# Token-major sums of squares for the norm factors, page-index setup by mask and fold, and one product moved to the Vector engine

A Trainium2 kernel in Tile, reviewed for correctness before it was run.

## The reference

~~~python
import math
import jax
import jax.numpy as jnp
from jax import lax
import numpy as np
D_MODEL = 1024
BATCH = 1
SEQ = 512
DEPTH = 2
DEC_BATCH = 8
DEC_SEQ = 8
PAST_LEN = 2048
PAGE_SIZE = 128
N_META = 16
D_FF = 2816
SSD_HEADS = 8
SSD_HEAD_DIM = 64
SSD_INNER = SSD_HEADS * SSD_HEAD_DIM
SSD_GROUPS = 2
SSD_STATE = 64
SSD_CONV = 4
SSD_CONV_DIM = SSD_INNER + 2 * SSD_GROUPS * SSD_STATE
CHUNK = 128
SB_HEADS = 8
SB_HEAD_DIM = 64
SB_WIDTH = SB_HEADS * SB_HEAD_DIM
BLOCK_Q = 128
D_MIX = SSD_INNER + SB_WIDTH
IN_COLS = SSD_INNER + SSD_CONV_DIM + SSD_HEADS + 3 * SB_WIDTH
EPS = 1e-6
kernel_name = 'hymba_ssd_stickbreaking_macaron_step'
def rms_norm(x, g):
    xf = x.astype(jnp.float32)
    y = xf * lax.rsqrt(jnp.mean(xf * xf, axis=-1, keepdims=True) + EPS)
    return (y * g.astype(jnp.float32)).astype(x.dtype)
def swiglu(h, w_gu, w_down):
    g, u = jnp.split(h @ w_gu, 2, axis=-1)
    return (jax.nn.silu(g) * u) @ w_down
def causal_conv(u, buf, w, b):
    L = u.shape[1]
    up = jnp.concatenate([buf.astype(u.dtype), u], axis=1)
    acc = up[:, 0:L] * w[0]
    for j in range(1, SSD_CONV):
        acc = acc + up[:, j:j + L] * w[j]
    return jax.nn.silu(acc + b), up[:, L:]
def ssd_scan(x, dt, A, Bm, Cm, h0):
    b, L, nh, p = x.shape
    n = Bm.shape[-1]
    Q = CHUNK if L % CHUNK == 0 else L
    c = L // Q
    x = x.reshape(b, c, Q, nh, p)
    dt = dt.reshape(b, c, Q, nh)
    Bm = Bm.reshape(b, c, Q, nh, n)
    Cm = Cm.reshape(b, c, Q, nh, n)
    cs = jnp.cumsum(dt * A, axis=2)
    xdt = x * dt[..., None]
    seg = cs[:, :, :, None, :] - cs[:, :, None, :, :]
    causal = jnp.tril(jnp.ones((Q, Q), dtype=bool))[None, None, :, :, None]
    decay = jnp.exp(jnp.where(causal, seg, -jnp.inf))
    scores = jnp.einsum('bcthn,bcshn->bctsh', Cm, Bm) * decay
    y_diag = jnp.einsum('bctsh,bcshp->bcthp', scores, xdt)
    to_end = jnp.exp(cs[:, :, -1:, :] - cs)
    states = jnp.einsum('bcshn,bcsh,bcshp->bchpn', Bm, to_end, xdt)
    chunk_decay = jnp.exp(cs[:, :, -1, :])
    def step(h_prev, inp):
        st, dec = inp
        return h_prev * dec[..., None, None] + st, h_prev
    h_last, h_prev = lax.scan(step, h0, (jnp.moveaxis(states, 1, 0), jnp.moveaxis(chunk_decay, 1, 0)))
    h_prev = jnp.moveaxis(h_prev, 0, 1)
    y_off = jnp.einsum('bcthn,bcth,bchpn->bcthp', Cm, jnp.exp(cs), h_prev)
    return (y_diag + y_off).reshape(b, L, nh, p), h_last
def sb_block(q, start, k, v, key_valid, bias):
    qlen, klen = q.shape[1], k.shape[1]
    z = jnp.einsum('bqhd,bkhd->bhqk', q, k).astype(jnp.float32) * (SB_HEAD_DIM ** -0.5)
    z = z + bias.astype(jnp.float32)[None, :, None, None]
    qpos = start + jnp.arange(qlen)
    kpos = jnp.arange(klen)
    allowed = (kpos[None, :] < qpos[:, None]) & key_valid[None, :]
    log_stay = jnp.where(allowed, jax.nn.log_sigmoid(-z), 0.0)
    log_after = lax.cumsum(log_stay, axis=3, reverse=True) - log_stay
    w = jnp.where(allowed, jnp.exp(jax.nn.log_sigmoid(z) + log_after), 0.0)
    return jnp.einsum('bhqk,bkhd->bqhd', w.astype(v.dtype), v)
def mixer(h, lp, conv_buf, ssm_h0, k_past, v_past, front_pad):
    b, L, _ = h.shape
    f32 = jnp.float32
    sizes = (SSD_INNER, SSD_CONV_DIM, SSD_HEADS, SB_WIDTH, SB_WIDTH, SB_WIDTH)
    z, xbc, dt_raw, q, k, v = jnp.split(h @ lp['w_in'], np.cumsum(sizes)[:-1].tolist(), axis=-1)
    xbc_c, new_conv = causal_conv(xbc, conv_buf, lp['conv_w'], lp['conv_b'])
    xs, Bm, Cm = jnp.split(xbc_c, [SSD_INNER, SSD_INNER + SSD_GROUPS * SSD_STATE], axis=-1)
    hpg = SSD_HEADS // SSD_GROUPS
    xs = xs.reshape(b, L, SSD_HEADS, SSD_HEAD_DIM).astype(f32)
    Bm = jnp.repeat(Bm.reshape(b, L, SSD_GROUPS, SSD_STATE), hpg, axis=2).astype(f32)
    Cm = jnp.repeat(Cm.reshape(b, L, SSD_GROUPS, SSD_STATE), hpg, axis=2).astype(f32)
    dt = jax.nn.softplus(dt_raw.astype(f32) + lp['dt_bias'].astype(f32))
    A = -jnp.exp(lp['A_log'].astype(f32))
    def padf(a):
        return jnp.pad(a, [(0, 0), (front_pad, 0)] + [(0, 0)] * (a.ndim - 2))
    y, h_last = ssd_scan(padf(xs), padf(dt), A, padf(Bm), padf(Cm), ssm_h0.astype(f32))
    y = y[:, front_pad:] + lp['D_skip'].astype(f32)[:, None] * xs
    y = y.reshape(b, L, SSD_INNER) * jax.nn.silu(z.astype(f32))
    yg = y.reshape(b, L, SSD_GROUPS, SSD_INNER // SSD_GROUPS)
    yg = yg * lax.rsqrt(jnp.mean(yg * yg, axis=-1, keepdims=True) + EPS)
    y_ssd = (yg.reshape(b, L, SSD_INNER) * lp['ssd_norm'].astype(f32)).astype(h.dtype)
    q = rms_norm(q.reshape(b, L, SB_HEADS, SB_HEAD_DIM), lp['q_norm'])
    k = rms_norm(k.reshape(b, L, SB_HEADS, SB_HEAD_DIM), lp['k_norm'])
    v = v.reshape(b, L, SB_HEADS, SB_HEAD_DIM)
    bias = lp['sb_bias']
    if k_past is None:
        P = front_pad + L
        pad4 = ((0, 0), (front_pad, 0), (0, 0), (0, 0))
        qp, kp, vp = jnp.pad(q, pad4), jnp.pad(k, pad4), jnp.pad(v, pad4)
        valid = jnp.arange(P) >= front_pad
        nb = P // BLOCK_Q
        q_blocks = jnp.moveaxis(qp.reshape(b, nb, BLOCK_Q, SB_HEADS, SB_HEAD_DIM), 1, 0)
        starts = jnp.arange(nb) * BLOCK_Q
        o = lax.map(lambda a: sb_block(a[0], a[1], kp, vp, valid, bias), (q_blocks, starts))
        o = jnp.moveaxis(o, 0, 1).reshape(b, P, SB_HEADS, SB_HEAD_DIM)[:, front_pad:]
    else:
        k_all = jnp.concatenate([k_past.astype(k.dtype), k], axis=1)
        v_all = jnp.concatenate([v_past.astype(v.dtype), v], axis=1)
        valid = jnp.ones((k_all.shape[1],), dtype=bool)
        o = sb_block(q, k_past.shape[1], k_all, v_all, valid, bias)
    y_sb = rms_norm(o.reshape(b, L, SB_WIDTH), lp['sb_out_norm'])
    out = jnp.concatenate([y_ssd, y_sb], axis=-1) @ lp['w_out']
    return out, new_conv, h_last, k, v
def layer(x, lp, conv_buf, ssm_h0, k_past, v_past, front_pad):
    x = x + 0.5 * swiglu(rms_norm(x, lp['norm_ffn1']), lp['ffn1_w_gu'], lp['ffn1_w_down'])
    m, new_conv, h_last, k, v = mixer(rms_norm(x, lp['norm_mix']), lp, conv_buf, ssm_h0, k_past, v_past, front_pad)
    x = x + m
    x = x + 0.5 * swiglu(rms_norm(x, lp['norm_ffn2']), lp['ffn2_w_gu'], lp['ffn2_w_down'])
    return x, new_conv, h_last, k, v
def setup_inputs(seed: int = 0) -> dict:
    key = jax.random.key(seed)
    ks = iter(jax.random.split(key, 32))
    f32 = jnp.float32
    n_pages = PAST_LEN // PAGE_SIZE
    n_phys = (5 * DEC_BATCH * n_pages + 3) // 4
    def nrm(shape, scale):
        return scale * jax.random.normal(next(ks), shape, f32)
    def gain(shape):
        return 1.0 + nrm(shape, 0.02)
    x_prompt = nrm((BATCH, SEQ, D_MODEL), 1.0)
    x_sample = nrm((DEC_BATCH, DEC_SEQ, D_MODEL), 1.0)
    cache_k = nrm((DEPTH, n_phys, PAGE_SIZE, SB_HEADS, SB_HEAD_DIM), 1.0)
    cache_v = nrm((DEPTH, n_phys, PAGE_SIZE, SB_HEADS, SB_HEAD_DIM), 1.0)
    state_ssm = nrm((DEPTH, DEC_BATCH, SSD_HEADS, SSD_HEAD_DIM, SSD_STATE), 0.1)
    state_conv = nrm((DEPTH, DEC_BATCH, SSD_CONV - 1, SSD_CONV_DIM), 1.0)
    page_table = jax.random.permutation(next(ks), n_phys)[:DEC_BATCH * n_pages].reshape(DEC_BATCH, n_pages).astype(jnp.int32)
    meta_tokens = nrm((N_META, D_MODEL), 1.0)
    norm_ffn1 = gain((DEPTH, D_MODEL))
    ffn1_w_gu = nrm((DEPTH, D_MODEL, 2 * D_FF), D_MODEL ** -0.5)
    ffn1_w_down = nrm((DEPTH, D_FF, D_MODEL), D_FF ** -0.5)
    norm_mix = gain((DEPTH, D_MODEL))
    w_in = nrm((DEPTH, D_MODEL, IN_COLS), D_MODEL ** -0.5)
    conv_w = nrm((DEPTH, SSD_CONV, SSD_CONV_DIM), SSD_CONV ** -0.5)
    conv_b = nrm((DEPTH, SSD_CONV_DIM), 0.02)
    dt0 = jnp.exp(jax.random.uniform(next(ks), (DEPTH, SSD_HEADS), f32, math.log(1e-3), math.log(1e-1)))
    dt_bias = dt0 + jnp.log(-jnp.expm1(-dt0))
    A_log = jnp.log(jax.random.uniform(next(ks), (DEPTH, SSD_HEADS), f32, 1.0, 16.0))
    D_skip = gain((DEPTH, SSD_HEADS))
    ssd_norm = gain((DEPTH, SSD_INNER))
    q_norm = gain((DEPTH, SB_HEAD_DIM))
    k_norm = gain((DEPTH, SB_HEAD_DIM))
    sb_bias = jax.random.uniform(next(ks), (DEPTH, SB_HEADS), f32, -7.0, -5.0)
    sb_out_norm = gain((DEPTH, SB_WIDTH))
    w_out = nrm((DEPTH, D_MIX, D_MODEL), (2 * DEPTH * D_MIX) ** -0.5)
    norm_ffn2 = gain((DEPTH, D_MODEL))
    ffn2_w_gu = nrm((DEPTH, D_MODEL, 2 * D_FF), D_MODEL ** -0.5)
    ffn2_w_down = nrm((DEPTH, D_FF, D_MODEL), D_FF ** -0.5)
    return {'x_prompt': x_prompt, 'x_sample': x_sample, 'cache_k': cache_k, 'cache_v': cache_v,
            'state_ssm': state_ssm, 'state_conv': state_conv, 'page_table': page_table,
            'meta_tokens': meta_tokens, 'norm_ffn1': norm_ffn1, 'ffn1_w_gu': ffn1_w_gu,
            'ffn1_w_down': ffn1_w_down, 'norm_mix': norm_mix, 'w_in': w_in, 'conv_w': conv_w,
            'conv_b': conv_b, 'dt_bias': dt_bias, 'A_log': A_log, 'D_skip': D_skip,
            'ssd_norm': ssd_norm, 'q_norm': q_norm, 'k_norm': k_norm, 'sb_bias': sb_bias,
            'sb_out_norm': sb_out_norm, 'w_out': w_out, 'norm_ffn2': norm_ffn2,
            'ffn2_w_gu': ffn2_w_gu, 'ffn2_w_down': ffn2_w_down}
def reference(x_prompt, x_sample, cache_k, cache_v, state_ssm, state_conv, page_table, meta_tokens,
              norm_ffn1, ffn1_w_gu, ffn1_w_down, norm_mix, w_in, conv_w, conv_b, dt_bias, A_log,
              D_skip, ssd_norm, q_norm, k_norm, sb_bias, sb_out_norm, w_out, norm_ffn2, ffn2_w_gu,
              ffn2_w_down):
    params = {'norm_ffn1': norm_ffn1, 'ffn1_w_gu': ffn1_w_gu, 'ffn1_w_down': ffn1_w_down,
              'norm_mix': norm_mix, 'w_in': w_in, 'conv_w': conv_w, 'conv_b': conv_b,
              'dt_bias': dt_bias, 'A_log': A_log, 'D_skip': D_skip, 'ssd_norm': ssd_norm,
              'q_norm': q_norm, 'k_norm': k_norm, 'sb_bias': sb_bias, 'sb_out_norm': sb_out_norm,
              'w_out': w_out, 'norm_ffn2': norm_ffn2, 'ffn2_w_gu': ffn2_w_gu,
              'ffn2_w_down': ffn2_w_down}
    bp = x_prompt.shape[0]
    db = x_sample.shape[0]
    meta = jnp.broadcast_to(meta_tokens[None].astype(x_prompt.dtype), (bp, N_META, D_MODEL))
    xp = jnp.concatenate([meta, x_prompt], axis=1)
    front_pad = (-xp.shape[1]) % CHUNK
    xs = x_sample
    kp_l, vp_l, sp_l, cp_l, ks_l, vs_l, ss_l, cs_l = [], [], [], [], [], [], [], []
    for l in range(DEPTH):
        lp = {name: arr[l] for name, arr in params.items()}
        conv0 = jnp.zeros((bp, SSD_CONV - 1, SSD_CONV_DIM), xp.dtype)
        ssm0 = jnp.zeros((bp, SSD_HEADS, SSD_HEAD_DIM, SSD_STATE), jnp.float32)
        xp, c_p, s_p, k_p, v_p = layer(xp, lp, conv0, ssm0, None, None, front_pad)
        k_past = cache_k[l][page_table].reshape(db, -1, SB_HEADS, SB_HEAD_DIM)
        v_past = cache_v[l][page_table].reshape(db, -1, SB_HEADS, SB_HEAD_DIM)
        xs, c_s, s_s, k_s, v_s = layer(xs, lp, state_conv[l], state_ssm[l], k_past, v_past, 0)
        kp_l.append(k_p); vp_l.append(v_p); sp_l.append(s_p); cp_l.append(c_p)
        ks_l.append(k_s); vs_l.append(v_s); ss_l.append(s_s); cs_l.append(c_s)
    y_prompt = xp[:, N_META:]
    return (y_prompt, xs, jnp.stack(kp_l), jnp.stack(vp_l), jnp.stack(sp_l), jnp.stack(cp_l),
            jnp.stack(ks_l), jnp.stack(vs_l), jnp.stack(ss_l), jnp.stack(cs_l))
_drawn_inputs = setup_inputs
def setup_inputs(seed=0):
    import zlib
    import numpy as np
    out = dict(_drawn_inputs(seed))
    spreads = {}
    factors = {'norm_ffn1': 3.367,
     'D_skip': 49.191,
     'ssd_norm': 19.392,
     'q_norm': 6.533,
     'k_norm': 2.89,
     'sb_out_norm': 20.272,
     'norm_ffn2': 5.226}
    for name, (base, spread) in spreads.items():
        noise = np.random.default_rng([zlib.crc32(name.encode()), seed]).standard_normal(out[name].shape)
        drawn = base * np.exp(spread * noise) if base else spread * noise
        out[name] = jnp.asarray(drawn.astype(out[name].dtype))
    for name, factor in factors.items():
        out[name] = (out[name] * factor).astype(out[name].dtype)
    return out
~~~

## The kernel before

This version passed the check below.

Parts that the change does not touch are left out, as marked.

~~~python
from contextlib import ExitStack, contextmanager, nullcontext
import numpy as np
import concourse.bass as bass
import concourse.tile as tile
from concourse import mybir
F32 = mybir.dt.float32
F32R = mybir.dt.float32r
BF16 = mybir.dt.bfloat16
I32 = mybir.dt.int32
AF = mybir.ActivationFunctionType
ALU = mybir.AluOpType
PSUM = bass.MemoryType.PSUM
DRAM = bass.MemoryType.DRAM
D = 1024
KD = 8
DFF = 2816
NTOK = 592
NPHYS = 160
BIG = -30000.0
FAR = -1e20
CHUNKS = [(0, 16), (16, 128), (144, 128), (272, 128), (400, 128), (528, 64)]
def const_arrays():
    p = np.arange(128)
    f = np.float32
    a32 = np.arange(32)
    c = {}
    c["ident"] = np.eye(128)
    c["ones"] = np.ones((128, 1))
    c["half"] = p[:, None] // 64 == np.arange(32)[None, :]
    o8 = np.zeros((128, 64))
    q64 = np.arange(64)
    same = q64[:, None] // 8 == q64[None, :] // 8
    o8[:64] = same
    c["one8"] = o8
    c["srep"] = p[:, None] % 32 == p[None, :] % 32
    a16 = np.arange(16)[None, :]
    c["sel16"] = (p[:, None] % 8 == a16 % 8) & (p[:, None] // 32 % 2 == a16 // 8)
    c["mko"] = ((p[:, None] // 8) % 4 == np.arange(4)[None, :])
    sm = np.zeros((128, 8))
    sm[:64] = q64[:, None] // 8 == np.arange(8)[None, :]
    c["seqm"] = sm
    dsel = np.zeros((128, 8))
    for h in range(8):
        dsel[h, h] = 1.0
        dsel[32 + h, h] = 1.0
    c["dsel"] = dsel
    c["koff"] = ((p % 8) * 16)[:, None]
    c["voff"] = ((p % 32) * 4)[:, None]
    c["kt16"] = np.broadcast_to(np.arange(16)[None, :], (128, 16))
    return {k: np.ascontiguousarray(v.reshape(128, -1)).astype(f) for k, v in c.items()}
def mask_arrays():
    p = np.arange(128)
    q64 = np.arange(64)
    same = q64[:, None] // 8 == q64[None, :] // 8
    m = {}
    m["id"] = np.eye(128)
    m["ns"] = np.where(p[None, :] < p[:, None], 0.0, FAR)
    m["nd"] = np.where(p[:, None] <= p[None, :], 0.0, BIG)
    r = p[:, None] % 32
    m["n4"] = np.where(np.arange(32)[None, :] < r, 0.0, BIG)
    n8s = np.zeros((128, 64))
    n8d = np.zeros((128, 64))
    n8s[:64] = np.where(same & (q64[None, :] < q64[:, None]), 0.0, BIG)
    n8s[64:] = n8s[:64]
    n8d[:64] = np.where(same & (q64[:, None] <= q64[None, :]), 0.0, BIG)
    m["n8s"] = n8s
    m["n8d"] = n8d
    m["tri"] = p[:, None] <= p[None, :]
    t8 = np.zeros((128, 64))
    t8[:64] = same & (q64[:, None] <= q64[None, :])
    m["tri8"] = t8
    return {k: v.astype(np.float32) for k, v in m.items()}
def pack(d):
    off, o = {}, 0
    for k, v in d.items():
        off[k] = (o, v.shape[1])
        o += v.shape[1]
    return off, np.ascontiguousarray(np.concatenate(list(d.values()), 1))
ORDER = "dts conv k z scan kfin vout P0-8 P8-10 P10-12 mix newk tail kout xload".split()
PRI = {"gemm": 508, "scan": 0, "kfin": 1140, "newk": 2458, "dts": 0, "gemm:k": 0, "gemm:conv": 199, "gemm:wo": 693, "tail": 799, "gemm:z": 1391}
UNIT = {
# ... lines 82 to 88 left out
class Kern:
    def __init__(self, tc, ctx, I, O, CA, CM):
        self.tc, self.nc, self.I, self.O = tc, tc.nc, I, O
        self.CA, self.CM = CA, CM
        pool = lambda name, bufs, **kw: ctx.enter_context(tc.tile_pool(name=name, bufs=bufs, **kw))
# ... lines 94 to 107 left out
    def cst(self, shape, name, dt=F32):
        return self.cp.tile(shape, dt, name=name)
    def act(self, name, shape=None, dt=F32):
        return self.ap.tile(shape or [128, NTOK], dt, name=name, tag="a")
    def tmp(self, name, shape=None, dt=F32):
        return self.tp.tile(shape or [128, 620], dt, name=name, tag="t")
    XTAGS = ["dec", "dec", "hx", "hx", "e2", "xd", "xe", "yt"]
    def hidden(self, name):
        self.nh = (getattr(self, "nh", 0) + 1) % 16
        if self.nh < 2:
            return self.kv.tile([128, NTOK], F32R, name=name, tag="kn", bufs=6)
        return self.ap.tile([128, NTOK], F32R, name=name, tag="a")
    def ssd(self, name, shape, tag=None):
        tag = tag or name
        return self.xp.tile(shape, F32, name=name, tag=tag, bufs=self.XTAGS.count(tag))
    def xtiles(self):
        self.X = [self.xp.tile([128, NTOK], F32, name=f"x{k}", tag=t, bufs=self.XTAGS.count(t))
                  for k, t in enumerate(self.XTAGS)]
    def half(self, name, dt=F32R, shape=None):
        return self.hp_.tile(shape or [128, NTOK], dt, name=name, tag="xh")
    def small(self, name, shape, dt=F32, bufs=None):
        return self.sm.tile(shape, dt, name=name, tag=name, bufs=bufs)
    WIDE, NARROW, PAST = ("g", "pm", "g", "pm", "g", "sc"), ("g",), ("sc", "pw", "po")
    def bank(self, name, shape=None, cycle=None):
        cycle = cycle or self.cycle
        self.turn += 1
        tag = cycle[self.turn % len(cycle)]
        pool = {"g": self.pg, "pm": self.pm}.get(tag, self.pq)
        return pool.tile(shape or [128, 512], F32, name=name, tag=tag)
    def pair(self, name, cycle=None):
        return [self.bank(f"{name}{h}", None, cycle) for h in range(2)]
    def own(self, tag, shape):
        return self.pq.tile(shape, F32, name=tag, tag=tag)
    def mis(self, shape, name="mis"):
        return self.pm.tile(shape, F32, name=name, tag="pm")
    @contextmanager
    def together(self, after=()):
# ... lines 145 to 161 left out
        for w in dict.fromkeys(need):
            self.tc.add_manual_dep(first, w, sync, reason="together")
        for i in self.after:
            self.tc.add_manual_dep(first, i.name, order, reason="together")
        for x, y in zip(g, g[1:]):
            self.tc.add_manual_dep(y, x.name, order, reason="together")
# ... lines 168 to 188 left out
    def setup(self):
        nc, I = self.nc, self.I
        off, arr = self.CA
        w = arr.shape[1]
        call = self.call = self.cst([128, w], "call")
        nc.sync.dma_start(call[:, 0:129], I["c_const"][:, 0:129])
        for k, (o, n) in off.items():
            setattr(self, "c_" + k, call[:, o:o + n])
        self.ident = self.c_ident
        self.identr = self.cst([128, 128], "identr", F32R)
        nc.vector.tensor_copy(self.identr, self.ident)
        self.flows, self.hold, self.wait_done, self.gn, self.gl, self.gi = [], False, [], "", "", 0
        self.eps = self.cst([128, 1], "eps")
        nc.vector.memset(self.eps, 1e-6)
        self.XH, self.XL = [None] * KD, [None] * KD
        self.cols(0, 296)
        self.par = self.cst([128, 128], "par")
        self.pcol = {}
        self.params(0, ("norm_ffn1", "norm_mix", "norm_ffn2"))
        self.load_x()
        self.norm_end()
    def params(self, r0, names):
        nc, I = self.nc, self.I
        pr = self.tmp("prow")
        r = 0
        for nm in names:
# ... lines 215 to 218 left out
            else:
                src = I[nm].rearrange("l j (k p) -> (l j k) p", p=128) if nm == "conv_w" else \
                    I[nm].rearrange("l (k p) -> (l k) p", p=128)
                n = src.shape[0]
                nc.sync.dma_start(pr[r:r + n, 0:128], src)
            self.pcol[nm] = (r0 + r, n // 2)
# ... lines 225 to 228 left out
    def setup_rest(self):
        nc, I = self.nc, self.I
        w = self.call.shape[1]
        nc.sync.dma_start(self.call[:, 129:w], I["c_const"][:, 129:w])
        self.params(48, ("conv_w", "conv_b", "ssd_norm", "sb_out_norm", "q_norm", "k_norm"))
        off, arr = self.CM
        n = off["tri"][0]
        mall = self.cst([128, n], "mall", BF16)
        self.trir = self.cst([128, 192], "trir", F32R)
        for o, m, dst in ((0, n, mall), (n, 192, self.trir)):
            mt = self.tmp("mt")
            nc.sync.dma_start(mt[:, 0:m], I["c_mask"][:, o:o + m])
            nc.vector.tensor_copy(dst, mt[:, 0:m])
# ... lines 242 to 244 left out
        self.tri = self.trir.bitcast(F32)
        dk = self.tmp("dk")
        nc.sync.dma_start(dk[0:8, 0:2], I["D_skip"].rearrange("l (j h) -> (l j) h", h=2))
        d2 = self.tmp("d2")
        nc.vector.tensor_copy(d2[0:8, 0:128].rearrange("p (h d) -> p h d", h=2),
                              dk[0:8, 0:2].unsqueeze(2).to_broadcast([8, 2, 64]))
        dpt = self.mis([128, 8], "dpt")
        nc.tensor.transpose(dpt, d2[0:8, 0:128], self.ident[0:8, 0:8])
        self.dcol = self.cst([128, 8], "dcol")
        nc.vector.tensor_copy(self.dcol, dpt)
        self.hp = self.cst([128, 48], "hp")
        for i, nm in enumerate(("dt_bias", "A_log", "sb_bias")):
            nc.sync.dma_start(self.hp[:, i * 16:(i + 1) * 16],
                              I[nm].rearrange("l h -> (l h)").partition_broadcast(128))
        self.nA = self.cst([128, 16], "nA")
        nc.scalar.activation(self.nA, self.hp[:, 16:32], AF.Exp)
        nc.vector.tensor_scalar(self.nA, self.nA, -1.0, None, ALU.mult)
        self.nb = self.cst([128, 16], "nb")
        nc.vector.tensor_scalar(self.nb, self.hp[:, 32:48], -1.0, None, ALU.mult)
        self.b8 = self.cst([128, 16], "b8")
        nc.vector.tensor_scalar(self.b8, self.hp[:, 32:48], 8.0, None, ALU.mult)
        self.bq = self.cst([128, 8], "bq")
        for h in range(4):
            v = self.hp[32 * h:32 * h + 32, 32:48].rearrange("p (x h) -> p x h", h=4)[:, :, h]
            nc.vector.tensor_copy(self.bq[32 * h:32 * h + 32, 0:4], v)
            nc.vector.tensor_scalar(self.bq[32 * h:32 * h + 32, 4:8], v, -1.0, None, ALU.mult)
        self.bt4 = self.cst([128, 8], "bt4")
        for m in range(4):
            v = self.hp[32 * m:32 * m + 32, 32:48].rearrange("p (l m h) -> p l m h", l=2, h=2)[:, :, m, :]
            o = self.bt4[32 * m:32 * m + 32, :].rearrange("p (s l h) -> p s l h", s=2, l=2)
            nc.vector.tensor_copy(o[:, 0], v)
            nc.vector.tensor_scalar(o[:, 1], v, -1.0, None, ALU.mult)
        ptk = self.cst([128, 8], "ptk", I32)
        ptv = self.cst([128, 32], "ptv", I32)
        pt = I["page_table"]
        for g in range(16):
            nc.sync.dma_start(ptk[8 * g:8 * g + 8, :], pt[:, g].partition_broadcast(8))
        ptr = pt.rearrange("b (a x) -> x (b a)", x=4)
        for x in range(4):
            nc.sync.dma_start(ptv[32 * x:32 * x + 32, :], ptr[x].partition_broadcast(32))
        kf = self.cst([128, 8], "kf")
        vf = self.cst([128, 32], "vf")
        nc.vector.tensor_copy(kf, ptk)
        nc.vector.tensor_copy(vf, ptv)
        nc.vector.tensor_scalar(kf, kf, 128.0, self.c_koff, ALU.mult, ALU.add)
        nc.vector.tensor_scalar(vf, vf, 128.0, self.c_voff, ALU.mult, ALU.add)
        nc.vector.tensor_scalar(kf, kf, 0.5, None, ALU.mult)
        nc.vector.tensor_scalar(vf, vf, 0.5, None, ALU.mult)
        self.kidx, self.vidx = [], []
        for l in range(2):
            ki = self.cst([128, 8, 8], f"ki{l}", I32)
            nc.vector.scalar_tensor_tensor(ki, kf.unsqueeze(2).to_broadcast([128, 8, 8]), float(l * NPHYS * 64),
                                           self.c_kt16[:, 0:8].unsqueeze(1).to_broadcast([128, 8, 8]),
                                           ALU.add, ALU.add)
            vi = self.cst([128, 32, 2], f"vi{l}", I32)
            nc.vector.scalar_tensor_tensor(vi, vf.unsqueeze(2).to_broadcast([128, 32, 2]), float(l * NPHYS * 64),
                                           self.c_kt16[:, 0:2].unsqueeze(1).to_broadcast([128, 32, 2]),
                                           ALU.add, ALU.add)
            self.kidx.append(ki)
            self.vidx.append(vi)
        self.kflat = I["cache_k"].rearrange("l n (x k) h d -> (l n x) (k h d)", k=2)
        self.vflat = I["cache_v"].rearrange("l n (x k) h d -> (l n x) (k h d)", k=2)
        self.QBD = [self.cst([128, 16, 4, 8], f"qbd{i}") for i in range(1)]
        for t in self.QBD:
            nc.gpsimd.memset(t, 0.0)
        self.Cbd = [self.cst([128, 2, 128], f"cbd{i}") for i in range(1)]
        for t in self.Cbd:
            nc.gpsimd.memset(t, 0.0)
        self.car = [self.cst([128, 128], f"car{i}") for i in range(2)]
        self.tot = [self.cst([128, 128], f"tot{i}") for i in range(2)]
        for t in self.car + self.tot:
            nc.gpsimd.memset(t, 1.0)
        self.dtw = [self.cst([128, 4, 40], f"dtw{h}", F32R) for h in range(2)]
        for t in self.dtw:
            nc.gpsimd.memset(t.bitcast(F32), 0.0)
        self.zero = self.cst([128, 1], "zero")
        nc.gpsimd.memset(self.zero, 0.0)
    def pcl(self, nm, l, k):
        c, per = self.pcol[nm]
        c += l * per + k
        return self.par[:, c:c + 1]
    def load_x(self):
# ... lines 327 to 333 left out
        toks = [(self.kv.tile([128, 1024], F32, name="xt", tag="kn", bufs=6), n, c) for _, n, c in src]
# ... lines 335 to 339 left out
        for k in range(KD):
# ... lines 341 to 346 left out
            if k == 0:
                self.split0 = self.split(self.raw0, 4, 0)
            self.norm_tile(k, "norm_ffn1", 0, nc.gpsimd if k in (1, 3, 5) else nc.vector,
                           None if k % 2 else nc.gpsimd)
    def store_y(self, h):
        nc = self.nc
        for b in range(5):
# ... lines 354 to 358 left out
            dst = self.O["y_prompt"][0, b * 128:(b + 1) * 128, :] if b < 4 else \
                self.O["y_sample"].rearrange("b t d -> (b t) d")
            y = self.tmp("y", [128, 512])
            if b % 2:
                nc.scalar.activation(y[0:n, :], ps[0:n, :], AF.Copy)
# ... lines 364 to 372 left out
    def norm_tile(self, k, nm, l, eng=None, sqeng=None):
# ... lines 374 to 379 left out
        nc.vector.scalar_tensor_tensor(self.XL[k][:, a:b], x[:, a:b], gain, self.XH[k][:, a:b].bitcast(F32),
                                       ALU.mult, ALU.subtract)
        sq = self.tmp("sq")
        if sqeng:
            sqeng.tensor_tensor(sq[:, a:b], x[:, a:b], x[:, a:b], ALU.mult)
# ... lines 385 to 387 left out
            self.acc = sq
        elif k == KD - 1:
            self.sq = sq
        else:
            (eng or nc.vector).tensor_tensor(self.acc[:, a:b], self.acc[:, a:b], sq[:, a:b], ALU.add)
    def groups(self):
        return [self.c0 + 128 * i for i in range(4)] + [self.c1 - 128]
    def sums(self, A, B, x, w, t, sel):
        n = self.c1 - self.c0 - 512
        for p, c, m in ((A, self.c0, 512), (B, self.c0 + 512, n)):
            self.nc.tensor.matmul(p[w * x:w * x + w, 0:m], sel, t[:, c:c + m], start=True, stop=True)
            yield
    def by_token(self, A, B, wait):
        nc = self.nc
        n = self.c1 - self.c0
        s = self.tmp("sums")
        nc.scalar.activation(s[:, 0:512], A, AF.Copy)
        nc.scalar.activation(s[:, 512:n], B[:, 0:n - 512], AF.Copy)
        for _ in range(wait):
            yield
        for i in range(4):
            nc.tensor.transpose(A[:, 128 * i:128 * i + 128], s[:, 128 * i:128 * i + 128], self.ident)
            yield
        nc.tensor.transpose(B, s[:, n - 128:n], self.ident)
        yield
    def tok(self, nm, dt=F32, n=8, bufs=1):
        return self.small(nm, [128, 5, 8], dt, bufs)[:, :, 0:n]
    def gather_sums(self, A, B, n, w):
        nc = self.nc
        v = self.tok("rv", n=n)
        pA, pB = A.rearrange("p (g c) -> p g c", c=128), B.unsqueeze(1)
        for p, o in ((pA, v[:, 0:4]), (pB, v[:, 4:5])):
            if w:
                u = p[:, :, ::w]
                k = 128 // w
                s = self.tok("rs", n=4)[:, 0:p.shape[1]]
                nc.vector.tensor_copy(s[:, :, 0:k], u)
                while k > n:
                    k //= 2
                    d = o if k == n else s[:, :, 0:k]
                    nc.vector.tensor_tensor(d, s[:, :, 0:2 * k:2], s[:, :, 1:2 * k:2], ALU.add)
            else:
                nc.vector.tensor_copy(o.rearrange("p g (m u) -> p g m u", u=2),
                                      p.rearrange("p g (m c) -> p g m c", c=32)[:, :, :, 0:2])
        return v
    def rsqrt(self, v, n, inv):
        nc = self.nc
        y, w, hi, lo = self.tok("ry", n=n), self.tok("rw", n=n), self.tok("rhi", F32R, n), self.tok("rlo", F32R, n)
        nc.vector.tensor_scalar(v, v, inv, 1e-6, ALU.mult, ALU.add)
        nc.vector.tensor_scalar(y.bitcast(I32), v.bitcast(I32), -0.5, float(0x5f3759df), ALU.mult, ALU.add)
        for _ in range(3):
            nc.vector.tensor_tensor(w, y, y, ALU.mult)
            nc.vector.scalar_tensor_tensor(w, w, -0.5, v, ALU.mult, ALU.mult)
            nc.vector.scalar_tensor_tensor(y, w, 1.5, y, ALU.add, ALU.mult)
        nc.vector.tensor_copy(hi, y)
        nc.vector.tensor_tensor(lo, y, hi.bitcast(F32), ALU.subtract)
        return y, (hi, lo, y)
    def spread(self, out, r, i, j, w):
        n = 128 // w
        parts, one = (r[0:2], self.identr) if w == 1 else (r[2:3], self.ident)
        for x, part in enumerate(parts):
            for u in range(w):
                self.mm(out[n * u:n * u + n], part[:, i, j + u:j + u + 1].to_broadcast([128, n]), one,
                        start=(x == 0), stop=(x == len(parts) - 1), skip_group_check=True)
            yield
    def spread_all(self, r, j, w, A, B):
        for i in range(4):
            yield from self.spread(A[:, 128 * i:128 * i + 128], r, i, j, w)
        yield from self.spread(B, r, 4, j, w)
    def both(self, A, B, t):
        a, b = self.c0, self.c1
        return [(A, t[:, a:a + 512]), (B[:, 128 - (b - a - 512):128], t[:, a + 512:b])]
    def factor(self, squares, inv, wait):
        nc = self.nc
        R = self.R = self.cp.tile([128, NTOK], F32, name="R", tag="R")
        rt = self.rt = self.small("rt", [128, 5, 1], bufs=1)
        def flow():
            for _ in range(wait[0]):
                yield
            A, B = self.own("po", [128, 512]), self.own("pw", [128, 128])
            w = 128 // len(squares)
            for x, s in enumerate(squares):
                yield from self.sums(A, B, x, w, s, self.c_ones.to_broadcast([128, w]))
            yield from self.by_token(A, B, wait[1])
            y, r = self.rsqrt(self.gather_sums(A, B, 1, w), 1, inv)
            nc.vector.tensor_copy(rt, y)
            for _ in range(wait[2]):
                yield
            yield from self.spread_all(r, 0, 1, A, B)
            for p, o in self.both(A, B, R):
                nc.scalar.activation(o, p, AF.Copy)
            self.hold = False
        self.hold = True
        self.flows.append(flow())
    def norm_end(self):
        self.factor([self.acc, self.sq], 1.0 / D, (8, 0, 20))
        self.acc = self.sq = None
    def raw(self, src, r0, nk, c0, ncol):
        t = self.wp.tile([128, 4, 256], F32, name="raw", tag="raw", bufs=3)
# ... lines 487 to 489 left out
    def split(self, t, nk, j):
        nc = self.nc
        hi = self.wp.tile([128, 4, 128], F32R, name="whi", tag="whi", bufs=3)
        lo = self.wp.tile([128, 4, 128], F32R, name="wlo", tag="wlo", bufs=3)
# ... lines 494 to 497 left out
    def mm3(self, ps, hi, lo, nk, XH, XL, first, last):
        nc = self.nc
        for h in range(2):
            for k in range(nk):
                for i, (w, x) in enumerate(((hi, XH[k]), (hi, XL[k]), (lo, XH[k]))):
                    nc.tensor.matmul(ps[h][:, 0:self.n], w[:, k, :], self.hv(x)[:, h, :],
                                     start=(first and k == 0 and i == 0),
# ... lines 505 to 510 left out
    def drain(self):
        while self.flows:
            self.step()
    def ahead(self, what=None, unit=None):
# ... lines 515 to 524 left out
    def gemm(self, src, r0, nk, c0, XH, XL, done, wide=2):
        kcs = []
        k = 0
        while k < nk:
            n = min(4, nk - k)
            kcs.append((k, n))
# ... lines 531 to 536 left out
        def part(k, n, m, ps):
# ... lines 538 to 543 left out
            self.mm3(ps, hi, lo, n, XH[k:], XL[k:], k == 0, k + n == nk)
        wait = self.wait_done
        for m in range(wide):
            ps = self.pair("g")
            for k, n in kcs:
                part(k, n, m, ps)
            wait.append((done, m, ps))
            if not self.hold:
                with self.ahead(None, base + m):
                    for f, i, p in wait:
                        f(i, p)
                wait.clear()
    def ffn(self, wgu, wdn, after, between=None):
        nc = self.nc
        a, b = self.c0, self.c1
        R = self.R
        XH, XL = list(self.XH), list(self.XL)
# ... lines 561 to 590 left out
    def mixer(self, l):
        nc, I, O = self.nc, self.I, self.O
        win = I["w_in"][l]
        R = self.R
        XH, XL = list(self.XH), list(self.XL)
        spill = self.dr.tile([KD, 128, NTOK], F32, name=f"spill{l}")
# ... lines 597 to 599 left out
        S = {}
# ... lines 601 to 607 left out
        OT = q
# ... lines 609 to 640 left out
        def odone(m, ps):
            x = self.X[m]
            for p, v in self.each(ps, x):
                nc.vector.tensor_tensor(v, p, v, ALU.add)
        MH, ML = list(self.XH), list(self.XL)
        for mp in range(4):
            self.gemm(wo, 0, 4, mp * 256, MH, ML, lambda m, ps: odone(2 * mp + m, ps))
        nc.vector.tensor_tensor(self.oP, self.oP, self.tn, ALU.mult)
        nc.vector.tensor_tensor(self.oP, self.oP, self.on, ALU.add)
        for m in range(4):
            nc.vector.tensor_copy(OT[m][:, 512:528], self.tail[:, m, :])
# ... lines 652 to 655 left out
        MH, ML = list(self.XH), list(self.XL)
        def last(m, ps):
            t = self.tmp("ot")
            self.times_r(ps, t)
            x = self.X[m]
            a, b = self.c0, self.c1
            nc.vector.tensor_tensor(x[:, a:b], x[:, a:b], t[:, a:b], ALU.add)
            self.norm_tile(m, "norm_ffn2", l, nc.gpsimd)
        for mp in range(4):
            self.gemm(wo, 512, 4, mp * 256, MH[4:], ML[4:], lambda m, ps, mp=mp: last(2 * mp + m, ps))
        self.norm_end()
    def queries(self, win):
        nc, l = self.nc, self.l
        q = []
        g = self.pcl("q_norm", l, 0)
        A, B = self.own("sc", [128, 512]), self.own("pw", [128, 512])
        wait = (0, 16, 20)
        def flow(m, s):
            for _ in range(wait[0]):
                yield
            yield from self.sums(A, B, m, 32, s, self.c_half)
            if m < 3:
                return
            yield from self.by_token(A, B[:, 0:128], wait[1])
            v = self.gather_sums(A, B[:, 0:128], 8, 0)
            rt2 = self.tok("rt2", n=1)
            nc.vector.tensor_tensor(rt2, self.rt, self.rt, ALU.mult)
            nc.vector.tensor_tensor(v, v, rt2.to_broadcast([128, 5, 8]), ALU.mult)
            y, r = self.rsqrt(v, 8, 1.0 / 64)
            self.r8, self.nr8 = (self.small(n, [128, 5, 8], bufs=1) for n in ("r8", "nr8"))
            for _ in range(wait[2]):
                yield
            hb = B.rearrange("p (m t) -> p m t", m=4)
            for i in range(4):
                yield from self.spread(hb[:, i], r, 4, 2 * i, 2)
            nc.vector.tensor_scalar(self.r8, y, 0.125, None, ALU.mult)
            nc.vector.tensor_scalar(self.nr8, y, -0.125, None, ALU.mult)
            self.qs, self.qt = self.small("qs", [128, 4, 64], bufs=1), self.small("qt", [128, 4, 32], bufs=1)
            for i in range(4):
                nc.vector.tensor_tensor(self.qs[:, i], q[i][:, 528:592], hb[:, i, 64:128], ALU.mult)
            qd = self.dr.tile([128, 256], F32, name=f"qd{l}")
            nc.sync.dma_start(qd, self.qs.rearrange("p m t -> p (m t)"))
            self.rep = self.cp.tile([128, 4, 4, 64], F32, name="rep", tag="rep")
# ... lines 699 to 703 left out
        def done(m, ps):
            t, s = self.act("q"), self.tmp("hsq")
            for (p, v), (_, w), h in zip(self.each(ps, t), self.each(ps, s), range(2)):
                nc.scalar.activation(w, p, AF.Square)
                nc.vector.scalar_tensor_tensor(v, p, g, self.hv(self.R)[:, h, :], ALU.mult, ALU.mult)
            q.append(t)
            self.flows.append(flow(len(q) - 1, s))
        for p in range(2):
            self.gemm(win, 0, 8, 1288 + p * 256, self.XH, self.XL, done)
        return q
    def heads(self, win, c0, nm):
        T = []
# ... lines 716 to 722 left out
    def head_norm(self, T, gain, cycle):
        nc = self.nc
        A, B = self.bank("ss", None, cycle), self.bank("ss", None, cycle)
        a, b = self.c0, self.c1
        run = lambda g: [None for _ in g]
        for m, t in enumerate(T):
            s = self.tmp("hsq")
            nc.scalar.activation(s[:, a:b], t[:, a:b], AF.Square)
            run(self.sums(A, B, m, 32, s, self.c_half))
        run(self.by_token(A, B[:, 0:128], 0))
        _, r = self.rsqrt(self.gather_sums(A, B[:, 0:128], 8, 0), 8, 1.0 / 64)
        g = self.pcl(gain, self.l, 0)
        B = self.bank("hb", [128, 4, 128], cycle)
        for m in range(4):
            A = self.bank("hb", None, cycle)
# ... lines 738 to 752 left out
    def k_out(self, k):
        for b in range(6):
            dst, c, n = self.kv_dst("k", b)
            t = self.tmp("ko", [128, 512])
            self.tok_major(k, c, n, t)
            self.nc.sync.dma_start(dst, t[0:n, :])
    def values(self, win):
        nc, l = self.nc, self.l
        ps = [self.bank("v") for _ in range(5)]
        for kp in range(4):
            t = self.wp.tile([128, 4, 256], F32, name="raw", tag="raw", bufs=3)
            tv = t.rearrange("p a b -> p (a b)").rearrange("p (k c) -> p k c", k=2)
            nc.sync.dma_start(tv, win[kp * 256:kp * 256 + 256, 2312:2824].rearrange("(k p) c -> p k c", p=128))
            for u in range(2):
                k = 2 * kp + u
                hi, lo = self.split(t[:, 2 * u:2 * u + 2].rearrange("p a b -> p (a b)").rearrange("p (x c) -> p x c", c=128), 4, 0)
                for i, (w, x) in enumerate(((hi, self.XH[k]), (hi, self.XL[k]), (lo, self.XH[k]))):
                    for c, t0 in enumerate(self.groups()):
                        nc.tensor.matmul(ps[c], x[:, t0:t0 + 128], w.rearrange("p x c -> p (x c)"), start=(k == 0 and i == 0),
                                         stop=(k == 7 and i == 2))
                        self.step()
        self.vd = self.dr.tile([NTOK, 512], F32, name=f"vd{l}")
# ... lines 775 to 899 left out
    def chunk(self, c, t0, L, hT):
        nc, l, I, O = self.nc, self.l, self.I, self.O
        XC = self.XC
# ... lines 903 to 1039 left out
    def normed(self, tiles, groups, gains, inv, k0):
# ... lines 1041 to 1043 left out
        A, B = self.mis([128, 512], "gs"), self.mis([128, 128], "gs")
# ... lines 1045 to 1051 left out
        for g, grp in enumerate(groups):
            A, B = self.mis([128, 512], "gb"), self.mis([128, 128], "gb")
# ... lines 1054 to 1059 left out
    def gate_in(self, win):
        nc = self.nc
        a, b = self.c0, self.c1
        self.zd = self.dr.tile([4, 128, NTOK], F32, name=f"zd{self.l}")
        n = [0]
        def done(m, ps):
            z, s = self.tmp("zi"), self.tmp("zsg")
            self.times_r(ps, z)
            nc.scalar.activation(s[:, a:b], z[:, a:b], AF.Sigmoid)
# ... lines 1069 to 1073 left out
    def gates(self):
        nc = self.nc
        a, b = self.c0, self.c1
        for m in range(4):
            y = self.XC[m]
            z = self.tmp("z", [128, NTOK])
            nc.sync.dma_start(z[:, a:b], self.zd[m][:, a:b])
            nc.vector.tensor_tensor(y[:, a:b], y[:, a:b], z[:, a:b], ALU.mult)
    def mix_ssd(self):
        self.normed(self.XC, [(0, 1), (2, 3)], lambda m: self.pcl("ssd_norm", self.l, m), 1.0 / 256, 0)
    def mix_sb(self, OT):
        nc = self.nc
        a, b, n = self.c0, self.c1, self.n
        sq = []
        for m, t in enumerate(OT):
            gain = self.pcl("sb_out_norm", self.l, m)
            self.XH[4 + m], self.XL[4 + m] = self.half("mh"), self.half("ml")
            nc.scalar.activation(self.XH[4 + m][:, a:b], t[:, a:b], AF.Copy, scale=gain)
            nc.vector.scalar_tensor_tensor(self.XL[4 + m][:, a:b], t[:, a:b], gain, self.XH[4 + m][:, a:b].bitcast(F32),
                                           ALU.mult, ALU.subtract)
            s = self.tmp("gsq")
            nc.scalar.activation(s[:, a:b], t[:, a:b], AF.Square)
            sq.append(s)
# ... lines 1097 to 1101 left out
    def stay(self, st, rows, a, b):
        sv = st[0:rows, a + 1:b][:, ::-1]
        self.nc.vector.tensor_tensor_scan(sv, sv, self.zero[0:rows].to_broadcast([rows, b - a - 1]), 1.0, ALU.mult, ALU.add)
    def prompt_attn(self, q, k, OT, i0, i1):
        for i in range(i0, i1):
# ... lines 1107 to 1114 left out
    def pair_blocks(self, q, k, OT, m, blocks, i):
# ... lines 1116 to 1130 left out
                            start=False, stop=(b == seg[-1][0]), skip_group_check=True)
        be = []
        for hp in range(2):
            e, s = (self.half(x, F32, [128, 512]) for x in ("be", "st"))
            be.append(e)
            c = 8 * l + 2 * m + hp
            for b, s0, n in seg:
                h = 2 * m + hp
                zv = z[hp][:, s0:s0 + n]
                nc.scalar.activation(e[:, s0:s0 + n], zv, AF.Sigmoid, scale=self.r8[:, b, h:h + 1], bias=self.hp[:, 32 + c:33 + c])
                nc.scalar.activation(s[:, s0:s0 + n], zv, AF.Sigmoid, scale=self.nr8[:, b, h:h + 1], bias=self.nb[:, c:c + 1])
                self.stay(s, 128, s0, s0 + n)
            nc.gpsimd.tensor_tensor(e[:, 0:o - 1], e[:, 0:o - 1], s[:, 1:o], ALU.mult)
        def rest():
            wt = []
            for hp in range(2):
                p = new("zt")
                for kb in range(o // 128):
                    nc.tensor.transpose(p[:, kb * 128:(kb + 1) * 128], be[hp][:, kb * 128:(kb + 1) * 128], self.ident)
                w = self.kv.tile([128, 512], F32, name="wp", tag="wp", bufs=2)
                nc.scalar.activation(w[:, 0:o], p[:, 0:o], AF.Copy)
                wt.append(w)
            p = new("zo")
            with self.together():
                for b, s0, n in seg:
# ... lines 1156 to 1164 left out
    def prompt_tail(self, q, k):
        nc, l, V = self.nc, self.l, self.V
        self.tail = self.small("tail", [128, 4, 16], bufs=1)
        for hp in range(2):
# ... lines 1169 to 1187 left out
            wt = self.kv.tile([128, 512], F32, name="wp", tag="wp", bufs=2)
# ... lines 1189 to 1203 left out
    def new_keys(self, q, k):
# ... lines 1205 to 1208 left out
        for hp in range(2):
            z = self.bank("zn", [64, 4, 64], ("pm",))
            r0 = 64 * hp
            nc.tensor.matmul(z, self.m_id[r0:r0 + 64, r0:r0 + 64],
                             self.m_n8s[r0:r0 + 64, :].unsqueeze(1).to_broadcast([64, 4, 64]),
                             start=True, stop=False, skip_group_check=True)
            with self.together():
                for m in range(4):
                    self.mm(z[:, m, :], self.qs[r0:r0 + 64, m, :], k[m][r0:r0 + 64, 528:592],
                            start=False, stop=(m == 3), skip_group_check=True)
            nc.vector.tensor_tensor(zv[:, hp], z, bv[:, hp].unsqueeze(2).to_broadcast([64, 4, 64]), ALU.add)
        be = self.act("ben", [64, 8, 64])
        st = self.act("stn", [64, 8, 64])
        nc.scalar.activation(be, zs, AF.Sigmoid, scale=0.125)
        nc.scalar.activation(st, zs, AF.Sigmoid, scale=-0.125)
        for h in range(8):
            sv = st[:, h, 1:64][:, ::-1]
            nc.vector.tensor_tensor_scan(sv, sv, self.zero[0:64].to_broadcast([64, 63]), 1.0, ALU.mult, ALU.add)
        nc.vector.tensor_tensor(be[:, :, 0:63], be[:, :, 0:63], st[:, :, 1:64], ALU.mult)
        tot = self.small("totn", [64, 8], bufs=1)
# ... lines 1229 to 1241 left out
        wt = self.kv.tile([128, 512], F32, name="wp", tag="wp", bufs=2)
# ... lines 1243 to 1250 left out
    def past(self):
        self.oP = self.cp.tile([128, 4, 64], F32, name="oP", tag="oP")
# ... lines 1253 to 1263 left out
    def past_scores(self, s):
# ... lines 1265 to 1269 left out
        be = [self.kv.tile([128, 512], F32, name="pbe", tag="pb", bufs=4) for _ in range(2)]
        st = [self.kv.tile([128, 512], F32, name="pst", tag="pb", bufs=4) for _ in range(2)]
        for half in range(2):
            sc = self.own("sc", [128, 2, 256])
            for tb in range(2):
                kns, kts = [], []
                for u in range(2):
                    kn = self.kv.tile([128, 1024], F32, name="kn", tag="kn", bufs=6)
# ... lines 1278 to 1281 left out
                for quad in range(2):
                    kt = self.kv.tile([128, 4, 8, 32], F32, name="kt", tag="kt")
# ... lines 1284 to 1300 left out
    def past_weights(self, s, be, st):
# ... lines 1302 to 1317 left out
        for quad in range(2):
# ... lines 1319 to 1324 left out
            wt = self.kv.tile([128, 4, 16, 8], F32, name="wt", tag="wt")
# ... lines 1326 to 1329 left out
    def past_values(self, s, wts):
        nc, l = self.nc, self.l
        po = self.own("po", [128, 512])
        for e in range(2):
            for a2 in range(2):
                vs = []
                for a in (2 * a2, 2 * a2 + 1):
                    v = self.kv.tile([128, 2, 512], F32, name="v", tag="kn", bufs=6)
# ... lines 1338 to 1357 left out
    def run(self):
        I = self.I
# ... lines 1360 to 1370 left out
_INS = ["x_prompt", "x_sample", "cache_k", "cache_v", "state_ssm", "state_conv", "page_table", "meta_tokens",
# ... lines 1372 to 1374 left out
_OUTS = [("y_prompt", (1, 512, 1024)), ("y_sample", (8, 8, 1024)), ("k_prompt", (2, 1, 528, 8, 64)),
# ... lines 1376 to 1378 left out
def build(nc, inputs):
    arrays, I, O = {}, {}, {}
    CA, CM = pack(const_arrays()), pack(mask_arrays())
    given = {k: np.ascontiguousarray(inputs[k]) for k in _INS}
    given["c_const"], given["c_mask"] = CA[1], CM[1]
    for name, a in given.items():
        arrays["in_" + name] = a
        I[name] = nc.dram_tensor("in_" + name, a.shape, mybir.dt.from_np(a.dtype), kind="ExternalInput").ap()
    for name, shape in _OUTS:
        O[name] = nc.dram_tensor("out_" + name, shape, F32, kind="ExternalOutput").ap()
# ... lines 1389 to 1400 left out
~~~

## The change

The sums of squares behind the RMS factors are now produced token-major. The squared tile is the stationary operand and a ones or head-selector column is the moving one, so the copy, the transposes and the gather drop out of `factor` and `queries`. The page table is loaded by one broadcast DMA; masks `mg` and `mx` with a halving sum then pick each partition's pages, in place of twenty small DMAs. `rsqrt` writes its scaled input to a tile of its own so that it can read PSUM directly. The prompt attention's shifted product moves from GpSimd to the Vector engine.

~~~diff
--- before.py
+++ after.py
@@ -45,8 +45,10 @@
         dsel[32 + h, h] = 1.0
     c["dsel"] = dsel
     c["koff"] = ((p % 8) * 16)[:, None]
     c["voff"] = ((p % 32) * 4)[:, None]
+    c["mg"] = p[:, None] // 8 == a16
+    c["mx"] = p[:, None] // 32 == np.arange(4)[None, :]
     c["kt16"] = np.broadcast_to(np.arange(16)[None, :], (128, 16))
     return {k: np.ascontiguousarray(v.reshape(128, -1)).astype(f) for k, v in c.items()}
 def mask_arrays():
     p = np.arange(128)
@@ -273,20 +275,23 @@
             v = self.hp[32 * m:32 * m + 32, 32:48].rearrange("p (l m h) -> p l m h", l=2, h=2)[:, :, m, :]
             o = self.bt4[32 * m:32 * m + 32, :].rearrange("p (s l h) -> p s l h", s=2, l=2)
             nc.vector.tensor_copy(o[:, 0], v)
             nc.vector.tensor_scalar(o[:, 1], v, -1.0, None, ALU.mult)
-        ptk = self.cst([128, 8], "ptk", I32)
-        ptv = self.cst([128, 32], "ptv", I32)
-        pt = I["page_table"]
-        for g in range(16):
-            nc.sync.dma_start(ptk[8 * g:8 * g + 8, :], pt[:, g].partition_broadcast(8))
-        ptr = pt.rearrange("b (a x) -> x (b a)", x=4)
-        for x in range(4):
-            nc.sync.dma_start(ptv[32 * x:32 * x + 32, :], ptr[x].partition_broadcast(32))
+        pti = self.tmp("pti", [128, 128], I32)
+        nc.sync.dma_start(pti, I["page_table"].rearrange("b g -> (b g)").partition_broadcast(128))
+        ptf, sel = self.tmp("ptf", [128, 128]), self.tmp("sel", [128, 128])
+        nc.vector.tensor_copy(ptf, pti)
         kf = self.cst([128, 8], "kf")
         vf = self.cst([128, 32], "vf")
-        nc.vector.tensor_copy(kf, ptk)
-        nc.vector.tensor_copy(vf, ptv)
+        for out, m in ((kf, self.c_mg), (vf, self.c_mx)):
+            n, k = out.shape[1], m.shape[1]
+            sv = sel.rearrange("p (a g) -> p a g", g=k)
+            nc.vector.tensor_tensor(sv, ptf.rearrange("p (a g) -> p a g", g=k),
+                                    m.unsqueeze(1).to_broadcast([128, n, k]), ALU.mult)
+            while k > 1:
+                k //= 2
+                d = out.unsqueeze(2) if k == 1 else sv[:, :, 0:k]
+                nc.vector.tensor_tensor(d, sv[:, :, 0:k], sv[:, :, k:2 * k], ALU.add)
         nc.vector.tensor_scalar(kf, kf, 128.0, self.c_koff, ALU.mult, ALU.add)
         nc.vector.tensor_scalar(vf, vf, 128.0, self.c_voff, ALU.mult, ALU.add)
         nc.vector.tensor_scalar(kf, kf, 0.5, None, ALU.mult)
         nc.vector.tensor_scalar(vf, vf, 0.5, None, ALU.mult)
@@ -396,8 +401,13 @@
         n = self.c1 - self.c0 - 512
         for p, c, m in ((A, self.c0, 512), (B, self.c0 + 512, n)):
             self.nc.tensor.matmul(p[w * x:w * x + w, 0:m], sel, t[:, c:c + m], start=True, stop=True)
             yield
+    def token_sums(self, out, squares, sel):
+        for i, t0 in enumerate(self.groups()):
+            for x, t in enumerate(squares):
+                self.nc.tensor.matmul(out[:, i], t[:, t0:t0 + 128], sel, start=(x == 0), stop=(x == len(squares) - 1))
+                yield
     def by_token(self, A, B, wait):
         nc = self.nc
         n = self.c1 - self.c0
         s = self.tmp("sums")
@@ -413,9 +423,9 @@
     def tok(self, nm, dt=F32, n=8, bufs=1):
         return self.small(nm, [128, 5, 8], dt, bufs)[:, :, 0:n]
     def gather_sums(self, A, B, n, w):
         nc = self.nc
-        v = self.tok("rv", n=n)
+        v = self.tok("rg", n=n)
         pA, pB = A.rearrange("p (g c) -> p g c", c=128), B.unsqueeze(1)
         for p, o in ((pA, v[:, 0:4]), (pB, v[:, 4:5])):
             if w:
                 u = p[:, :, ::w]
@@ -432,9 +442,10 @@
         return v
     def rsqrt(self, v, n, inv):
         nc = self.nc
         y, w, hi, lo = self.tok("ry", n=n), self.tok("rw", n=n), self.tok("rhi", F32R, n), self.tok("rlo", F32R, n)
-        nc.vector.tensor_scalar(v, v, inv, 1e-6, ALU.mult, ALU.add)
+        s, v = v, self.tok("rv", n=n)
+        nc.vector.tensor_scalar(v, s, inv, 1e-6, ALU.mult, ALU.add)
         nc.vector.tensor_scalar(y.bitcast(I32), v.bitcast(I32), -0.5, float(0x5f3759df), ALU.mult, ALU.add)
         for _ in range(3):
             nc.vector.tensor_tensor(w, y, y, ALU.mult)
             nc.vector.scalar_tensor_tensor(w, w, -0.5, v, ALU.mult, ALU.mult)
@@ -464,13 +475,11 @@
         def flow():
             for _ in range(wait[0]):
                 yield
             A, B = self.own("po", [128, 512]), self.own("pw", [128, 128])
-            w = 128 // len(squares)
-            for x, s in enumerate(squares):
-                yield from self.sums(A, B, x, w, s, self.c_ones.to_broadcast([128, w]))
-            yield from self.by_token(A, B, wait[1])
-            y, r = self.rsqrt(self.gather_sums(A, B, 1, w), 1, inv)
+            P = B[:, 0:5].unsqueeze(2)
+            yield from self.token_sums(P, squares, self.c_ones)
+            y, r = self.rsqrt(P, 1, inv)
             nc.vector.tensor_copy(rt, y)
             for _ in range(wait[2]):
                 yield
             yield from self.spread_all(r, 0, 1, A, B)
@@ -672,16 +681,15 @@
         wait = (0, 16, 20)
         def flow(m, s):
             for _ in range(wait[0]):
                 yield
-            yield from self.sums(A, B, m, 32, s, self.c_half)
+            P = A[:, 0:40].rearrange("p (g h) -> p g h", g=5)
+            yield from self.token_sums(P[:, :, 2 * m:2 * m + 2], [s], self.c_half[:, 0:2])
             if m < 3:
                 return
-            yield from self.by_token(A, B[:, 0:128], wait[1])
-            v = self.gather_sums(A, B[:, 0:128], 8, 0)
-            rt2 = self.tok("rt2", n=1)
+            rt2, v = self.tok("rt2", n=1), self.tok("rq")
             nc.vector.tensor_tensor(rt2, self.rt, self.rt, ALU.mult)
-            nc.vector.tensor_tensor(v, v, rt2.to_broadcast([128, 5, 8]), ALU.mult)
+            nc.vector.tensor_tensor(v, P, rt2.to_broadcast([128, 5, 8]), ALU.mult)
             y, r = self.rsqrt(v, 8, 1.0 / 64)
             self.r8, self.nr8 = (self.small(n, [128, 5, 8], bufs=1) for n in ("r8", "nr8"))
             for _ in range(wait[2]):
                 yield
@@ -1139,9 +1147,9 @@
                 zv = z[hp][:, s0:s0 + n]
                 nc.scalar.activation(e[:, s0:s0 + n], zv, AF.Sigmoid, scale=self.r8[:, b, h:h + 1], bias=self.hp[:, 32 + c:33 + c])
                 nc.scalar.activation(s[:, s0:s0 + n], zv, AF.Sigmoid, scale=self.nr8[:, b, h:h + 1], bias=self.nb[:, c:c + 1])
                 self.stay(s, 128, s0, s0 + n)
-            nc.gpsimd.tensor_tensor(e[:, 0:o - 1], e[:, 0:o - 1], s[:, 1:o], ALU.mult)
+            nc.vector.tensor_tensor(e[:, 0:o - 1], e[:, 0:o - 1], s[:, 1:o], ALU.mult)
         def rest():
             wt = []
             for hp in range(2):
                 p = new("zt")
~~~

## The check

The check is the build for the chip, then a run in the instruction-level simulator with its race detector on. The run must end, and the outputs must be finite and agree with the reference within bounds. The ways it can end:

A. it passes
B. a data race: two accesses to the same memory (SBUF, PSUM or DRAM) that nothing orders, a PSUM bank conflict among them
C. a semaphore race: a wait that different increments can meet, or an increment or clear that is not ordered with a wait and can change what the wait sees
D. deadlock or hang: instructions wait on each other for ever, whether the build finds the cycle, the simulator stops, or the run times out
E. NaN or inf turns up in an output or on the way
F. wrong values: finite, but they differ from the reference by more than the check allows
G. a read of memory that was never written or still holds another tile's data, or an access out of bounds
H. the build refuses the kernel: no space, an operand or instruction that the hardware rules do not allow, or a check of the builder such as low-precision accumulation
I. the chip stops the program with an error

## The review, before the run

**Accumulation in one PSUM bank (least trust).** `token_sums` runs five groups into columns of one bank, with `start=(x == 0), stop=(x == len(squares) - 1)`.
- The Trainium skill's PSUM page says a first matmul clears the written bits of the whole 2 KiB bank on the quadrants it writes, but not the data.
- So group i+1 must not start between group i's matmuls. In code order it never does, because x is the inner loop.
- `acc` and `sq` become ready at different times, so a reorder would lose a partial sum. Tile orders accesses to one bank of one tile.
- `spread` with `w == 1` already relies on this: it runs hi with start, then lo without, column block after column block in one bank.
- In `queries` each matmul is a one-shot group, so later starts clear only bits.

**Values of the sums.**
- `out[:, i]` is [128, 1] or [128, 2], the stationary operand is `t[:, t0:t0 + 128]`, and the result is a sum over features per token.
- `groups()` gives c0+128i and c1-128, the same layout that `by_token` produced. Its last transpose took `s[:, n - 128:n]`, so the overlap with group 3 is unchanged and `both` still fits.
- `c_half[:, 0:2]` is p//64 == 0 and 1. Columns 2m and 2m+1 match the old (m u) order.
- All operands are F32.

**Unwritten reads.**
- `factor` reads only the five columns it wrote.
- `queries` reads 40 columns: four flows × five groups × two columns. The m = 3 flow reads after its own fifth matmul, and the earlier flows entered the list before it.
- The squared tiles were already read over c0 to c1.

**Banks.**
- `A` in `factor` and `B` in `queries` are now first written at the spread, later than before, which shortens their hold.
- `P` is read by the Vector engine before `spread_all` rewrites `B`. Both go through the same tile, so the order is tracked.
- Each Vector instruction has at most one PSUM input: `P` with `rt2`, or `P` with immediates.

**Single-slot small tiles.** `rsqrt` now takes a new `rv` while reading `s`. If `s` were also `rv`, the one slot would wait on itself. `gather_sums` uses `rg`, `queries` uses `rq`, and `factor` passes PSUM, so no visible caller does that.

**Flow length.**
- `factor` with two squares had 8+4+5+20+10 = 47 yields and now has 8+10+20+10 = 48.
- `hold` may drop one step later, so a finished pair may wait one more gemm unit.
- The flow's `token_sums` matmuls depend only on the squares and on their own banks, so they stay ready and likely no cycle forms.

**Page indices.**
- Old `ptk[8g+r, b]` = pt[b, g]. New `kf` views the flat table as [8, 16] and masks with p//8 == g.
- Old `ptv[32x+r, 4b+a]` = pt[b, 4a+x], at flat index (4b+a)·4+x. That is the [32, 4] view masked with p//32 == x.
- Folds run 16→8→4→2→1 and 4→2→1. Except in the last fold, which writes `kf` or `vf`, the output coincides exactly with the first input, and the second input is disjoint. Page numbers below 160 are exact in fp32.
- The masks lie past column 129 and arrive with the second `call` DMA, issued earlier in `setup_rest`.

**Slots of tag "t".** `pti` is free after its copy. In code order `ptf` and either `pti` or `sel` are live at the peak, which is two. `mix_sb` already holds four `gsq` tiles.

**SBUF space.** Constants grow by 20 columns (80 B), and `rg` and `rq` add 160 B each. `ptk` and `ptv` give back 160 B. The net is about +240 B per partition. The pools' sizes are not shown, so a build failure cannot be excluded.

**Vector product.** `e` and `s` are different tiles on the same partitions, and the in-place write coincides with the first input. Tile provides the waits.

**Numerics.** The sums stay in fp32 with fewer steps, and the Newton iterations are unchanged.

Chances: A 0.78, B 0.02, C 0.01, D 0.05, E 0.01, F 0.04, G 0.02, H 0.06, I 0.01.
Forecast: A.

## The result

The version passed the check. It also gave the right result on a Trainium2 chip.

## An earlier try

An earlier version of this change deadlocked:

~~~text
DeadlockException: Deadlock detected!
Tile raw_10278 (needed by I-10279, InstDMACopy from kernel.py::496) is waiting for a slot of tag 'raw' (without tag= or offset=, a tile's tag is its name) of pool 'wp' (bufs=3); all of that tag's slots are held by raw_10044, raw_10110, raw_10176.
Tile whi_10078 (needed by I-10080, InstActivation from kernel.py::504) is waiting for a slot of tag 'whi' (without tag= or offset=, a tile's tag is its name) of pool 'wp' (bufs=3); all of that tag's slots are held by whi_10012, whi_10046, whi_9980.
Tile rv_9050 (needed by I-9051, InstTensorScalarPtr from kernel.py::447) is waiting for a slot of tag 'rv' (without tag= or offset=, a tile's tag is its name) of pool 'sm' (bufs=1); all of that tag's slots are held by rv_9043.
Tile rs_9683 (needed by I-9684, InstTensorCopy from kernel.py::434) is waiting for a slot of tag 'rs' (without tag= or offset=, a tile's tag is its name) of pool 'sm' (bufs=1); all of that tag's slots are held by rs_9680.
Tile h0_23574 (needed by I-23575, InstDMACopy from kernel.py::1025) is waiting for a slot of tag 'hx' of pool 'xp' (bufs=2); all of that tag's slots are held by x2_9962, x3_9963.
[cut]
~~~

From that version to this one:

~~~diff
--- before.py
+++ after.py
@@ -418,19 +418,19 @@
         for i in range(4):
             nc.tensor.transpose(A[:, 128 * i:128 * i + 128], s[:, 128 * i:128 * i + 128], self.ident)
             yield
         nc.tensor.transpose(B, s[:, n - 128:n], self.ident)
         yield
     def tok(self, nm, dt=F32, n=8, bufs=1):
         return self.small(nm, [128, 5, 8], dt, bufs)[:, :, 0:n]
     def gather_sums(self, A, B, n, w):
         nc = self.nc
-        v = self.tok("rv", n=n)
+        v = self.tok("rg", n=n)
         pA, pB = A.rearrange("p (g c) -> p g c", c=128), B.unsqueeze(1)
         for p, o in ((pA, v[:, 0:4]), (pB, v[:, 4:5])):
             if w:
                 u = p[:, :, ::w]
                 k = 128 // w
                 s = self.tok("rs", n=4)[:, 0:p.shape[1]]
                 nc.vector.tensor_copy(s[:, :, 0:k], u)
                 while k > n:
                     k //= 2
~~~

## Which parts matter

Each of these was run through the same check:

- the change without its part at lines 277 to 288 (from `ptk = self.cst([128, 8], "ptk", I32)`) of the kernel before: passed the check
- the change without its part at lines 468 to 472 (from `w = 128 // len(squares)`) of the kernel before: passed the check

## Why

**The one-slot tile `rv`.** This is the only place that a run shows breaking. `tok` takes its tile through `small` with `bufs=1`, so each name has one slot.

In the earlier try `gather_sums` took `v = self.tok("rv", n=n)`, and `rsqrt` then ran `s, v = v, self.tok("rv", n=n)`. In code order the holder, `rv_9043`, comes first and the waiter, `rv_9050`, second. Line 447 of that file is `nc.vector.tensor_scalar(v, s, inv, 1e-6, ALU.mult, ALU.add)`. It writes the second tile and reads the first. The holder cannot be released before that instruction has read it, and that instruction cannot start before the holder is released.

The visible caller that hands one to the other is `head_norm`, with `self.rsqrt(self.gather_sums(A, B[:, 0:128], 8, 0), 8, 1.0 / 64)`. The numbers fit it: with `w` 0, the two copies and the four tiles `ry`, `rw`, `rhi` and `rlo` take the six numbers between 9043 and 9050. Part of `normed` is left out, so another caller of that branch cannot be ruled out.

The message has `rs_9683` waiting for the slot that `rs_9680` holds. They fit the two trips of the loop in `gather_sums` with a nonzero `w`, whose fold ends in the `rv` tile; no visible caller of that version passes such a `w`, so this caller is in code left out. The waits on `raw`, `whi` and `hx` read as consequences, but the cut message does not prove it.

The change between the two versions is one name, `rg` for `rv`. The kernel before was safe because it scaled in place, `nc.vector.tensor_scalar(v, v, inv, ...)`, and needed no second slot. The run without the new sums in `factor` also passed. There `rsqrt(self.gather_sums(A, B, 1, w), 1, inv)` comes back, so `rg` then `rv` holds on that path too. Naming the tile in `queries` `rv` instead of `rq` would recreate the same pattern (not run).

**Accumulation in one bank.** `start=(x == 0), stop=(x == len(squares) - 1)` sits in the inner loop, so all of a token group's matmuls come in code before the next group starts. A start clears the written bits of the whole bank on the quadrants it writes and leaves the data. Finished columns therefore survive, while a group still open would lose its first term. Swapping the two loops would let the later starts clear the earlier columns' bits, and in those columns the second square would overwrite the first (not run). In `queries` there is one square per group, so nothing accumulates.

**Coverage.** `queries` reads 40 columns: four flows, five groups, two columns each. `factor` reads the five columns it wrote, through `P = B[:, 0:5].unsqueeze(2)`. The reads are emitted before `spread` or `spread_all` rewrites a bank, and Tile orders accesses to one tile. The code of `step` is left out, so the order of the flows rests on the pass.

**Page indices.** The flat table index is 16b+g, so the [8, 16] view masked with `p // 8 == g` keeps one page per row. For values the index is 4(4b+a)+x, and the [32, 4] view masked with `p // 32 == x` does the same. All other terms are zero, so the sum is exact. The run without this part passed as well, so neither form is needed for the other parts.

**The moved product.** `e[:, 0:o - 1]` is both output and first input at the same addresses, and `s` is another tile.

**Not settled.** The parts in `queries` and the move to the Vector engine were not run apart. Neither the room left in SBUF nor any gain in time is shown.

## On a chip

The version gave the right result on a Trainium2 chip, so correctness there rests on that run and not on the simulator alone. The Trainium skill's PSUM page says written bits persist from earlier kernels on a core; in the code each group of `token_sums` opens with `start=(x == 0)`, which clears them. Nothing shown gives the time on the chip.

## The review in hindsight

The forecast was right. The deciding step was the paragraph on single-slot tiles: "If `s` were also `rv`, the one slot would wait on itself." It then closed the suspicion with the names in use: `rg` in `gather_sums`, `rq` in `queries`, and PSUM in `factor`. The earlier try failed in exactly this way, and the single renamed tile is what separates it from the version that passed.

One real gap is that the review wrote "no visible caller does that" without naming `head_norm`. That is the visible caller that passes the result of `gather_sums` straight to `rsqrt`, and so a place where the name matters.

The bank argument, put first as least trusted, was sound. The page-index formulas and the SBUF count also stand as worked, though the passing run does not confirm the byte count itself.

## What to carry to other kernels

When an in-place step on a tile from a one-slot tag becomes out of place, list every caller and compare the tag of the tile passed in with the tag of the new output. If they match within one pool and the step itself is a reader of the input, the build deadlocks on that slot. When several sums share one PSUM bank on the same quadrants and each opens with its own start, keep each sum's matmuls together, since a start clears the written bits of the whole bank on the quadrants it writes.
